# A change to a kernel

A Trainium2 kernel in raw Bass. Each change is traced through the code before it is run; then its result is given, and at the end why.

## The inputs

From the reference program:

~~~python
D_MODEL = 1024
BATCH = 1
SEQ = 512
DEPTH = 1
NSA_HEADS = 8
NSA_KV_GROUPS = 2
NSA_HPG = NSA_HEADS // NSA_KV_GROUPS
NSA_HEAD_DIM = 64
N_NSA_BRANCH = 3
CMP_LEN = 32
CMP_STRIDE = 16
CMP_HIDDEN = 128
SLC_LEN = 64
SLC_TOPK = 16
WINDOW = 512
Q_BLOCK = 128
FORCE_SCORE = 1.0e4
GLA_HEADS = 4
GLA_DK = 64
GLA_DV = 128
GLA_GATE_RANK = 16
GLA_GATE_TAU = 16.0
GLA_CHUNK = 64
ROPE_THETA = 500000.0
ROPE_DIM = NSA_HEAD_DIM // 4
D_FF = (8 * D_MODEL + 3 * 256 - 1) // (3 * 256) * 256
EPS = 1e-6
NEG_INF = -1e30
NSA_Q_COLS = NSA_HEADS * NSA_HEAD_DIM
NSA_KV_COLS = N_NSA_BRANCH * 2 * NSA_KV_GROUPS * NSA_HEAD_DIM
NSA_GATE_COLS = NSA_HEADS * N_NSA_BRANCH
GLA_QK_COLS = GLA_HEADS * GLA_DK
GLA_V_COLS = GLA_HEADS * GLA_DV
MERGE_COLS = 2 * D_MODEL
IN_COLS = NSA_Q_COLS + NSA_KV_COLS + NSA_GATE_COLS + 2 * GLA_QK_COLS + 2 * GLA_V_COLS + GLA_GATE_RANK + MERGE_COLS
DEPTH_2 = 4
N_MIXERS = 3
N_MLA_LAYERS = (DEPTH_2 + 2) // 3
N_SWA_LAYERS = (DEPTH_2 + 1) // 3
def setup_inputs(seed=0):
    out = dict(first_inputs(seed))
    for name, value in second_inputs(seed + 1).items():
        if name != "x":
            out[name + "_2"] = value
    return out
def setup_inputs(seed=0):
    import zlib
    import numpy as np
    out = dict(_drawn_inputs(seed))
    spreads = {}
    factors = {'norm_mix': 3.541,
     'cmp_pe_k': 8.0,
     'cmp_pe_v': 3.364,
     'gla_gate_b': 3.56,
     'gla_norm': 7.549,
     'norm_ffn': 4.023,
     'norm_final': 2.828,
     'mla_q_norm_2': 8.0,
     'mla_kv_norm_2': 8.0,
     'swa_sinks_2': 8.0}
    for name, (base, spread) in spreads.items():
        noise = np.random.default_rng([zlib.crc32(name.encode()), seed]).standard_normal(out[name].shape)
        drawn = base * np.exp(spread * noise) if base else spread * noise
        out[name] = jnp.asarray(drawn.astype(out[name].dtype))
    for name, factor in factors.items():
        out[name] = (out[name] * factor).astype(out[name].dtype)
    return out
~~~

## The kernel

This version passes the check below. Parts that the changes do not touch are left out, as marked.

~~~python
import numpy as np
import concourse.bass as bass
from concourse import mybir
from contextlib import ExitStack
F = mybir.dt.float32
R = mybir.dt.float32r
B16 = mybir.dt.bfloat16
I32 = mybir.dt.int32
ALU = mybir.AluOpType
ACT = mybir.ActivationFunctionType
AX = mybir.AxisListType
mult, add, sub = ALU.mult, ALU.add, ALU.subtract
T = 512
# ... lines 14 to 33 left out
def tile(i):
    return slice(128 * i, 128 * i + 128)
def half(h):
    return slice(64 * (h % 2), 64 * (h % 2) + 64)
# ... lines 38 to 50 left out
    def next(self, *key):
        self.n += self.by
        if key and not self.counted:
            self.values[key] = self.n
        return (self.sem, self.by)
    def now(self):
        return (self.sem, self.n)
    def at(self, *key):
        return (self.sem, self.values[key] if self.counted else self.values.get(key, 0))
# ... lines 60 to 62 left out
    def wait_ge(self, *events):
        for sem, value in events:
            if value > self.seen.get(sem.name, 0):
                self.raw.wait_ge(sem, value)
                self.seen[sem.name] = value
def paced_steps(n, jobs, slots, score, value, after=lambda p: [], gates=False):
# ... lines 69 to 88 left out
    for p in range(n):
# ... lines 90 to 104 left out
        if p + 2 < n:
            before(after(p + 2))
            fill(p)
    return steps + ([("out", n - 1)] if gates else [])
def program(nc, A, out):
    top = ExitStack()
    with top:
# ... lines 112 to 114 left out
        def alloc(cm, name, shape, dt=F, side="left"):
            names[name] = names.get(name, 0) + 1
            return cm.enter_context(nc.sbuf_tensor(f"{name}_{names[name]}", shape, dt, side=side))
        XT = (alloc(top, "XTh", [128, 8, T], R), alloc(top, "XTl", [128, 8, T], R))
        Wh = [alloc(top, "Wh", [128, PIECE], R) for i in range(W_SLOTS)]
        Wl = [alloc(top, "Wl", [128, PIECE], R) for i in range(W_SLOTS)]
# ... lines 121 to 125 left out
        PS = [top.enter_context(nc.psum_tensor(f"PS{i}", [128, 512], F)) for i in range(8)]
        IDN = CST[:, C_ID:C_ID + 128]
        x_in = A["x"].rearrange("o (i p) d -> p (o i) d", p=128)
        def attention(cm, depth=2):
            return [alloc(cm, "P", [128, 2, 1280]) for _ in range(depth)], alloc(cm, "PT", [128, 2, 1280]), alloc(cm, "sm", [128, 24])
        def splits(cm, name, shape, **k):
            return [alloc(cm, name + "hl"[i], shape, R, **k) for i in range(2)]
        with ExitStack() as cm:
            H0 = alloc(cm, "H", [128, 2, D])
            LR, GW2 = alloc(cm, "LR", [16, T]), alloc(cm, "W2", [16, 256])
            WARM, ONES, ROW = alloc(cm, "warm", [128, T], B16), alloc(cm, "ones", [128, 128]), alloc(cm, "row", [128, D])
        with ExitStack() as cm:
            OB, OA = splits(cm, "OB", [128, 4, T]), splits(cm, "OA", [128, 4, T])
            with ExitStack() as c1:
                QR, QT = alloc(c1, "QR", [128, 4, T]), alloc(c1, "QT", [128, 4, T])
                KV = alloc(c1, "KV", [128, NT, T])
                KS = [alloc(c1, "KS", [128, T]) for _ in range(2)]
# ... lines 143 to 145 left out
                with ExitStack() as c2:
                    def new(name, shape):
                        return alloc(c2, name, shape, side="right")
                    GQ, GK = new("GQ", [128, 2, T]), new("GK", [128, 2, T])
# ... lines 150 to 154 left out
                    GC, S, Z, EX, T1 = (new(n, [128, T])[:, :] for n in ("C", "S", "Z", "EX", "T1"))
# ... lines 156 to 160 left out
                    with ExitStack() as c3:
                        Q4 = alloc(c3, "qn", [128, NT, T])
# ... lines 163 to 169 left out
                CT = [alloc(c1, "CT", [32, T]) for _ in range(2)]
                cmp_sm = alloc(c1, "cs", [128, 24])
                NB = [alloc(c1, "nb", [128, T]) for _ in range(7)]
            with ExitStack() as c1:
                MT = splits(c1, "MT", [128, 8, T])
                MG = [alloc(c1, "sg", [128, T]) for _ in range(2)]
# ... lines 176 to 182 left out
        def GF(f):
            return NB[f][:, :] if f < 7 else GB[:, 1, 0:T]
        def split(x):
            return x.rearrange("p (h c) -> p h c", h=2)
        with ExitStack() as cm:
            FS = splits(cm, "FS", [128, 7, PAIRS, 256])
            HT = [t.rearrange("p f q t -> p (f q t)")[:, 0:4 * T].rearrange("p (f t) -> p f t", t=T) for t in FS]
            SG = [alloc(cm, "sg", [128, T]) for _ in range(2)]
            HF, SF = (alloc(cm, n, [128, 4, 256]) for n in ("hf", "sf"))
            WP, W13 = alloc(cm, "WP", [128, PAIRS, 2, D]), alloc(cm, "W13", [128, PAIRS, 2, T])
            W4 = alloc(cm, "W4", [128, PAIRS, T])
            H2 = WP[:, 0, :, :]
        with ExitStack() as cm:
            CQ, CK = splits(cm, "CQ", [128, 3, T]), splits(cm, "CK", [128, 2, T])
            m_GT = alloc(cm, "GT", [128, 8, T])
            m_QT, m_KT = alloc(cm, "QT", [128, T]), alloc(cm, "KT", [128, T])
            QRT, KRT = alloc(cm, "QRT", [128, 8, T]), alloc(cm, "KRT", [128, T])
            m_V = alloc(cm, "V", [128, NT, D])
# ... lines 201 to 205 left out
            with ExitStack() as c1:
                QRn = alloc(c1, "QRn", [128, NT, T])
                RT = alloc(c1, "RT", [128, 2, 16, 16])
            m_att = attention(cm)
        with ExitStack() as cm:
            s_QT, s_KT = alloc(cm, "QT", [128, 8, T]), alloc(cm, "KT", [128, 4, T])
            s_V, s_GT = alloc(cm, "V", [128, NT, 256]), alloc(cm, "GT", [128, 8, T])
            SB = [alloc(cm, "SB", [128, 2, T]) for _ in range(2)]
            s_P = [[alloc(cm, "P", [128, 2, T]) for _ in range(2)] for _ in range(2)]
            s_PT = [alloc(cm, "PT", [128, 7, 128]) for _ in range(2)]
# ... lines 216 to 222 stand in the diff
                FZ, FT, FC = (alloc(c1, n, [32, T]) for n in ("FZ", "FT", "FC"))
                FB, FP = alloc(c1, "FB", [32, 1]), alloc(c1, "FP", [32, T], B16)
            f_att = attention(cm)
        GT = {"mla0": m_GT, "swa": s_GT, "fox": f_GT, "mla1": m_GT}
        before = {"mix": "n0", "ffn": "mix", "mla0": "ffn", "swa": "mla0", "fox": "swa", "mla1": "fox"}
        rms = {"n0": H0, "mix": H1, "ffn": None}
        gla_steps = [("scan", 0)]
        beside = {0: ["gv0", "gv1", "gv2", "gv3", "q0", "q1", "q2", "q3", "qr kv0", "kv1"],
# ... lines 231 to 261 left out
        psum_full = signal("psum_full")
        scores_full, turned_full, values_full = signal("scores_full"), signal("turned_full"), signal("values_full")
        by_act, by_dve, by_pool = signal("by_act"), signal("by_dve"), signal("by_pool")
# ... lines 265 to 269 left out
        decay_in = [signal(f"decay_in{p}", 16) for p in range(8)]
        row_zero, row_in = signal("row_zero"), signal("row_in", 16)
        stored = [signal(f"stored{i}", 16) for i in range(NT)]
        signals = [*decay_in, row_zero, row_in, cst_in, *x_loaded, *x_again, *gain_in, *raw_in, *pair_in, weight_hi, weight_lo, weight_used, psum_full, scores_full,
                   turned_full, values_full, by_act, by_dve, by_pool, *gla_in, *cmp_in, mask_in, sink_in, bias_in, *norm_in, *stored]
        pieces, used, bank, due = [], {}, {}, {}
# ... lines 276 to 295 left out
        def tensor(raw):
# ... lines 297 to 304 left out
            def done(signal, *key):
                if not signal.counted:
                    due[signal, key] = min(count[0] + AHEAD + (key[:2] == ("swa", 1)) + 2 * (key == ("fu", 21)), len(used) + W_SLOTS)
# ... lines 308 to 335 left out
            def proj_T(key, src, rhs, ready, *readers):
                i, n, kts = columns(src)
                b = take(key)
                e.wait_ge(weight_lo.at(i), *free(b), *ready)
                for a in range(kts):
                    ins = mm3(PS[b][0:n, :], part(i, a, n), pair(rhs, ALL, a, ALL), a == 0, a == kts - 1)
                ins.then_inc(*done(psum_full, *key))
                used[i] = psum_full.now()
                give(b, *readers)
# ... lines 345 to 407 left out
            def turn_tile(s, i):
                H = rms.get(s)
                src = X[:, i, :] if H is None else H[:, i % 2, :]
                for c in range(2):
                    b = take(("xt", s, i, c))
                    e.wait_ge(by_dve.at("normed", s, i, c), *free(b), cst_in.at("all"))
# ... lines 414 to 447 left out
            def scores(s, p, products, ready):
                bs = {(u, i): take(("score", s, p, u, i)) for i in (1, 2, 3) for u in range(2)}
                places = {(u, i): (bs[u, HOST[i]], c0) for u, i, c0 in SCORES}
                for n, (operands, order) in enumerate(products):
                    last = {(u, HOST[i]): (u, i) for u, i in order} if n == len(products) - 1 else {}
                    for u, i in order:
                        b, c0 = places[u, i]
                        cols = 128 * (i + 1)
                        ends = last.get((u, HOST[i])) == (u, i)
                        e.wait_ge(*free(b), *ready)
                        ins = pe.matmul(PS[b][:, c0:c0 + cols], *operands(u, i, cols), start=n == 0 and i != 0, stop=ends)
                        if ends:
                            ins.then_inc(*done(scores_full, s, p, u, HOST[i]))
                for (u, i), b in bs.items():
                    give(b, (by_act, ("exp", s, p, u, LAST[i])))
            paired = [(u, i) for i in (1, 2, 0, 3) for u in range(2)]
# ... lines 464 to 488 left out
            e.wait_ge(by_dve.at("ones"), row_in.at("all"))
# ... lines 490 to 521 left out
            for nm, c in (("gq", 0), ("ga", 0), ("ga", 1), ("gk", 0), ("gq", 1), ("gk", 1)):
                if nm == "ga":
                    b = take(("ga", c))
                    e.wait_ge(*free(b), gla_in[0].at("all"), by_act.at("lr"))
# ... lines 526 to 536 left out
            def nsa_job(name):
# ... lines 538 to 559 left out
                elif name in ("ck", "cv"):
# ... lines 561 to 563 left out
                    e.wait_ge(cmp_in[j].at("all"), *free(b))
# ... lines 565 to 593 left out
                elif name == "co":
                    for j in range(2):
                        for g in range(2):
                            b = take(("co", j, g))
                            e.wait_ge(by_dve.at("hc", j, 1), cmp_in[j].at("all"), *free(b))
# ... lines 599 to 674 left out
            P, PT, _ = n_att
# ... lines 676 to 762 left out
            for c, (f0, n) in enumerate(CHUNKS):
                for f in range(f0, f0 + n):
                    if f >= 2:
# ... lines 766 to 771 left out
                        proj_T(("fg", f), wg[:, :, tile(f)], XT, [normed("mix", 3)], (by_act, ("fg", f)))
                        proj_T(("fu", f), wu[:, :, tile(f)], XT, [normed("mix", 3)], (by_dve, ("fu", f)))
# ... lines 774 to 777 left out
            def mla(li):
                s = f"mla{li}"
                x_ready = normed(before[s], 3)
                w = by_rows(A["mla_w_in_2"][li])
                P, PT, _ = m_att
                first_N(s, (s, "ca"), w[:, :, 0:336], 336, by_dve)
                proj_N((s, "cb"), cut(w[:, :, 336:672], 336), 336, XT, lambda t: [x_ready], by_dve)
# ... lines 785 to 793 left out
                def prep(x):
                    hs = (2 * x, 2 * x + 1)
                    proj_T((s, "pq", x), [(w_q[:, :, h, 0:64], 64 * j) for j, h in enumerate(hs)], CQ, c_ready, (by_act, (s, "pq", x)))
                    proj_T((s, "pk", x), [(w_kv[:, :, h, 0:64], 64 * j) for j, h in enumerate(hs)], CK, c_ready, (by_dve, (s, "pk", x)))
# ... lines 798 to 818 left out
                def nope(u, i, n):
                    return m_QT[half(u), tile(i)], m_KT[half(u), 0:n]
# ... lines 821 to 825 left out
                for kind, x in mla_steps:
# ... lines 827 to 830 left out
                    elif kind == "score":
                        scores(s, x, [(nope, paired), (turned_part(x), paired)], [by_act.at(s, "pq", x), by_dve.at(s, "pk", x), by_dve.at(s, "ckr"), by_act.at(s, "qt", 3), by_dve.at(s, "qt", 3)])
# ... lines 833 to 839 left out
                outproj(s, by_rows(A["mla_w_out_2"][li]), XT, lambda a: [by_dve.at(s, "out", a)], turned=li == 0)
            mla(0)
            s, x_ready = "swa", [normed("mla0", 3)]
            w = by_rows(A["swa_w_in_2"][0])
            first_T("swa", [((s, "k0"), w[:, :, 1024:1152], [(by_dve, (s, "k0"))])]
                    + [((s, f"q{f}"), w[:, :, tile(f)], [(by_act, (s, f"q{f}"))]) for f in range(3)])
            for kind, x in swa_steps:
                if kind == "job":
                    if x[0] == "g":
                        gate(s, int(x[1]), w[:, :, 1536:2560])
                    elif x[0] == "q":
                        proj_T((s, x), w[:, :, tile(int(x[1]))], XT, x_ready, (by_act, (s, x)))
                    elif x == "v":
                        proj_N((s, "v"), cut(w[:, :, 1280:1536], 256), 256, XT, lambda t: x_ready, by_dve)
                    else:
                        proj_T((s, x), w[:, :, 1152:1280], XT, x_ready, (by_dve, (s, x)))
                elif kind == "score":
                    for t in range(2):
                        bs = [take(("score", s, x, u, t)) for u in range(2)]
                        for i in (2 * t, 2 * t + 1):
                            lo = max(0, i - 1)
                            c0 = 256 * (i % 2)
                            for u, b in enumerate(bs):
                                e.wait_ge(*free(b), by_dve.at(s, f"k{x // 4}"), by_act.at(s, f"q{x}"))
                                ins = pe.matmul(PS[b][:, c0 + (128 if i == 0 else 0):c0 + 256], s_QT[half(u), x, tile(i)],
                                                s_KT[half(u), x // 2, 128 * lo:128 * i + 128], start=True, stop=True)
                                if i % 2:
                                    ins.then_inc(*done(scores_full, s, x, u, t))
# ... lines 868 to 877 left out
                elif kind == "value":
                    b = take((s, "o", x))
                    e.wait_ge(by_act.at("turned", s, x, 1, 0), by_dve.at("turned", s, x, 1, 1), *free(b), by_dve.at(s, "v", 3))
                    for i in range(NT):
                        js = [j for j in (i - 1, i) if j >= 0]
                        for j in js:
                            for u in range(2):
                                ins = pe.matmul(PS[b][half(u), tile(i)], s_V[:, j, 64 * (x // 2):64 * (x // 2) + 64],
                                                s_PT[u][:, BANDS.index((j, i)), :], start=j == js[0], stop=j == i)
                    ins.then_inc(*done(values_full, s, x))
                    give(b, (by_dve, (s, "o", x)))
            outproj(s, by_rows(A["swa_w_out_2"][0]), XT, lambda a: [by_dve.at("swa", "out", a)])
            s, x_ready = "fox", [normed("swa", 3)]
# ... lines 891 to 897 stand in the diff
                    decay_loads[count[0]] = f - (x == "q1")
# ... lines 899 to 907 stand in the diff
                def operands(u, i, n):
                    r = 64 * (i in (0, 2)) + 32 * u
                    return CX[r:r + 6, x, 0, tile(i)], CX[r:r + 6, x, 1, 0:n]
                return operands
            fox_job("v0")
            for kind, x in fox_steps:
# ... lines 914 to 922 stand in the diff
                    b = take((s, "o", x))
                    e.wait_ge(by_dve.at(s, "v", x // 4, 3), *free(b))
                    values(s, x, PT, lambda u, j: f_V[:, j, 128 * x + 64 * u:128 * x + 64 * u + 64], PS[b], last=[])
                    give(b, (by_dve, (s, "o", x)))
            outproj(s, by_rows(A["fox_w_out_2"][0]), XT, lambda a: [by_dve.at("fox", "out", a)])
            mla(1)
        def scalar(raw):
# ... lines 930 to 932 left out
            def weights(signal, *key):
                rounded(due[signal, key])
            def rounded(n):
                while parts[0] < min(len(pieces), n):
# ... lines 937 to 941 left out
                    act.copy(Wh[i % W_SLOTS][:, 0:m], raw_of(i)[:, 0:m]).then_inc(*weight_hi.next(i))
                    parts[0] += 1
            def after(signal, *key):
                weights(signal, *key)
                e.wait_ge(signal.at(*key))
# ... lines 947 to 951 left out
            def square(s, i, c, ready):
# ... lines 953 to 956 left out
                elif i >= 2 and s != "ffn":
                    after(psum_full, "xt", s, i - 2, 1)
# ... lines 959 to 965 left out
            def turned_tile(s, i, wait=after):
                for c in range(2):
                    wait(psum_full, "xt", s, i, c)
                    ps = bank["xt", s, i, c][:, :].rearrange("p (j t) -> p j t", j=4)
                    act.copy(XT[0][:, 4 * c:4 * c + 4, tile(i)], ps).then_inc(*by_act.next("xt_hi", s, i, c))
# ... lines 971 to 973 left out
            def norm_tail(s):
                for i in range(NT):
                    st = ST[:, i, :]
                    after(psum_full, "y", s, i, 1)
# ... lines 978 to 993 left out
            def high(dst, src, *key):
                act.copy(dst, src).then_inc(*by_act.next(*key))
            def exps(s, p, Ps, sm):
                P = Ps[p % len(Ps)]
                for u, i, c0 in SCORES:
                    n = 128 * (i + 1)
                    if p >= len(Ps):
                        after(turned_full, s, p - len(Ps), 4)
                    weights(scores_full, s, p, u, HOST[i])
# ... lines 1003 to 1012 left out
            def turned(s, p, PT):
                for g in BY_ACT:
                    u = TURNS[g][0][0]
                    base, n = PLACE[TURNS[g][0][1]], 512
                    after(turned_full, s, p, g)
                    if p:
                        after(values_full, s, p - 1)
                    act.copy(PT[:, u, base:base + n], bank["turn", s, p, g][:, 0:n]).then_inc(*by_act.next("turned", s, p, g))
            def gate(s, f):
                after(psum_full, "g", s, f)
                act.activation(GT[s][:, f, :], bank["g", s, f][:, :], ACT.Tanh, scale=0.5).then_inc(*by_act.next("tanh", s, f))
            def gated(s, f):
                after(psum_full, "g", s, 7)
                weights(values_full, s, f)
                e.wait_ge(by_dve.at(s, "o", f))
                high(XT[0][:, f, :], GT[s][:, f, :], "out_hi", s, f)
# ... lines 1029 to 1036 left out
            e.wait_ge(row_zero.at("all"), by_dve.at("row"))
            act.dma_start(ROW[0:1, :], A["norm_mix"]).then_inc(*row_in.next("all"))
# ... lines 1039 to 1054 left out
            act.dma_start(GW2[:, :], A["gla_gate_w2"][0]).then_inc(*gla_in[0].next("all"))
            for c in range(2):
                act.dma_start(BC[:, c:c + 1], A["gla_gate_b"][0, tile(c)].rearrange("(p o) -> p o", o=1)).then_inc(*gla_in[1].next("all"))
            act.dma_start(GG[:, :], A["gla_norm"].broadcast_to([128, 128])).then_inc(*gla_in[2].next("all"))
            act.dma_start(MK[:, :, :], A["cst"][:, C_GLA:C_DIST].rearrange("p (m n) -> p m n", m=8)).then_inc(*gla_in[3].next("all"))
# ... lines 1060 to 1064 left out
            act.copy(LR[:, :], bank["lr",][32:48, :]).then_inc(*by_act.next("lr"))
# ... lines 1066 to 1068 left out
            for c in range(2):
                after(psum_full, "gq", c)
                act.mul(GQ[:, c, :], bank["gq", c][:, :], 0.125).then_inc(*by_act.next("gq", c))
                after(psum_full, "gk", c)
                act.copy(GK[:, c, :], bank["gk", c][:, :]).then_inc(*by_act.next("gk", c))
            for j, nm in enumerate("kv"):
                for g in range(2):
                    act.dma_start(PF[j][:, 64 * g:64 * g + 64], A[f"cmp_pe_{nm}"][0]).then_inc(*cmp_in[j].next("all"))
                act.dma_start(CW2[j][:, :], A[f"cmp_{nm}_w2"][0]).then_inc(*cmp_in[j].next("all"))
            act.dma_start(MC[:, :, :, :], A["cmask"].rearrange("p (u i n) -> p u i n", u=2, i=NT)).then_inc(*mask_in.next("all"))
            def nsa_job(name):
# ... lines 1080 to 1094 left out
                elif name in ("ck", "cv"):
# ... lines 1096 to 1098 left out
                    for u in range(2):
                        act.copy(KF8[64 * u:64 * u + 64, :, 35:67], bank["c", j][64:128, u:512:2].rearrange("p (q r) -> p r q", r=8)).then_inc(*by_act.next("c_in", j))
# ... lines 1101 to 1155 left out
            for kind, x in nsa_steps:
# ... lines 1157 to 1161 left out
                elif kind == "score":
                    a, c = x // 2, x % 2
                    if c == 0:
                        if a:
                            c_turn(a - 1)
                        weights(psum_full, "cmp", a)
# ... lines 1168 to 1174 left out
                elif kind == "value" and x % 2:
                    a = x // 2
                    after(values_full, "nsa", x)
# ... lines 1178 to 1185 left out
            for f in range(8):
                if f < 7:
                    tanhs(f + 1)
                weights(psum_full, "ua", f)
                e.wait_ge(by_dve.at("merged", f))
                act.mul(MT[0][:, f, :], MG[f % 2][:, :], 0.5).then_inc(*by_act.next("mt_hi", f))
                if f >= 4:
                    act.dma_start(X[:, f - 4, :], x_in[:, f - 4, :]).then_inc(*x_again[f - 4].next("all"))
# ... lines 1194 to 1198 left out
            for c, (f0, n) in enumerate(CHUNKS):
                for f in range(f0, f0 + n):
                    s, q = f % 2, (f - f0) // 2
                    after(psum_full, "fg", f)
# ... lines 1203 to 1205 left out
                    weights(psum_full, "fu", f)
# ... lines 1207 to 1217 left out
            def mla(li):
# ... lines 1219 to 1226 left out
                for i in range(NT):
                    for c0, n, j in ((0, 384, 0), (384, 256, 4)):
                        after(psum_full, s, "cb", i)
# ... lines 1230 to 1238 left out
                for i in range(NT):
                    after(psum_full, s, "ct", i)
# ... lines 1241 to 1243 left out
                after(psum_full, s, "ck1")
                high(CK[0][:, 1, :], bank[s, "ck1"][:, :], s, "ck1_hi")
                scale = 96.0 ** -0.5
                for i in range(NT):
                    after(psum_full, s, "qr", i)
                    act.mul(QRn[:, i, :], bank[s, "qr", i][:, :], scale).then_inc(*by_act.next(s, "qr", i))
                def prep(x):
                    after(psum_full, s, "pq", x)
                    if x:
                        after(scores_full, s, x - 1, 1, 3)
                    act.mul(m_QT[:, :], bank[s, "pq", x][:, :], scale).then_inc(*by_act.next(s, "pq", x))
# ... lines 1255 to 1257 left out
                for c in range(4):
                    after(psum_full, s, "qt", c)
                    for u in range(2):
                        high(QRT[half(u), 2 * c, :], bank[s, "qt", c][0:64, :], s, "qt", c)
# ... lines 1262 to 1276 left out
            mla(0)
            s = "swa"
            e.wait_ge(by_dve.at("normed", before[s], 3, 1))
            gains(s, A["ln_g_2"][1], A["ln_b_2"][1])
            new_stage(s)
            act.dma_start(SK[:, :], A["swa_sinks_2"].broadcast_to([128, 16])).then_inc(*sink_in.next("all"))
# ... lines 1283 to 1289 stand in the diff
                e.wait_ge(by_dve.at("max", s, x, u), sink_in.at("all"))
                for i in range(NT):
                    c = slice(256 * (i % 2), 256 * (i % 2) + 256)
                    act.activation(p[:, i // 2, c], SB[u][:, i // 2, c], ACT.Exp, bias=m[:, i:i + 1],
                                   accum_out=m[:, 4 + i:5 + i]).then_inc(*by_act.next())
                act.activation(m[:, 8:12], m[:, 0:4], ACT.Exp, bias=SK[:, 2 * x + u:2 * x + u + 1]).then_inc(*by_act.next("exp", s, x, u))
            for f in range(3):
                queries(s, f"q{f}", f)
            second = None
            for kind, x in swa_steps:
# ... lines 1300 to 1302 left out
                if kind == "job":
                    if x[0] == "g":
                        gate(s, int(x[1]))
                    elif x[0] == "q":
                        queries(s, x, int(x[1]))
# ... lines 1308 to 1310 left out
                elif kind == "score":
                    if x >= 2:
                        after(turned_full, s, x - 2, 1, 1)
                    banded(x, 0)
                    second = x
                elif kind == "turn":
                    for u in range(2):
                        after(turned_full, s, x, u, 0)
                        if x:
                            after(values_full, s, x - 1)
                        act.copy(s_PT[u][:, 0:4, :].rearrange("p a b -> p (a b)"), bank["turn", s, x, u, 0][:, 0:512]).then_inc(
# ... lines 1322 to 1325 left out
            norm_tail(s)
            s = "fox"
            P, PT, sm = f_att
            e.wait_ge(by_dve.at("normed", before[s], 3, 1))
            gains(s, A["ln_g_2"][2], A["ln_b_2"][2])
            new_stage(s)
# ... lines 1332 to 1344 stand in the diff
                    normalise(s, x, P, sm)
                elif kind == "turn":
                    turned(s, x, PT)
                elif kind == "out":
                    gated(s, x)
            logs()
            norm_tail(s)
            mla(1)
        def vector(raw):
# ... lines 1354 to 1412 left out
            def turned_tile(s, i):
                for c in range(2):
# ... lines 1415 to 1417 left out
                    ve.tensor_tensor(XT[1][:, cs, tile(i)], ps, XT[0][:, cs, tile(i)].bitcast(F), sub).then_inc(
                        *by_dve.next("xt", s, i, c))
            def residual(s, alpha, i, c, x_ready=None):
                cs = HALVES[c]
                e.wait_ge(psum_full.at("y", s, i, c), *([x_ready] if x_ready else []))
# ... lines 1423 to 1428 left out
            def norm_tail(s, alpha=ALPHA, x_ready=lambda i: None):
                for i in range(NT):
                    for c in range(1 if s == "mla1" and i >= 2 else 0, 2):
                        residual(s, alpha, i, c, x_ready(i))
# ... lines 1433 to 1436 left out
            def low(dst, src, hi, *key):
                ve.tensor_tensor(dst, src, hi.bitcast(F), sub).then_inc(*by_dve.next(*key))
            def copy(dst, src, *key):
                ve.tensor_copy(dst, src).then_inc(*by_dve.next(*key))
            def rope(x1, x2, o1, o2, cos, sin, t1, t2, *key):
# ... lines 1442 to 1447 left out
                ve.tensor_tensor(o1, o1, t1, sub).then_inc(*by_dve.next())
                ve.tensor_tensor(o2, o2, t2, add).then_inc(*by_dve.next(*key))
            def maxima(s, p, sm):
                for n, (u, i, c0) in enumerate(SCORES):
                    h = HOST[i]
                    if n == 0 or h != HOST[SCORES[n - 1][1]]:
                        for v in range(2):
                            e.wait_ge(scores_full.at(s, p, v, h))
# ... lines 1456 to 1507 left out
            e.wait_ge(cst_in.at("all"))
# ... lines 1509 to 1512 left out
            e.wait_ge(*[gla_in[j].at("all") for j in range(4)])
# ... lines 1514 to 1586 left out
            def differences(dp, li):
# ... lines 1588 to 1598 left out
                ve.tensor_tensor(e3[:, :, 0, :], middle, s3[:, :, 0, :], sub).then_inc(*by_dve.next())
                if m >= 64:
                    ve.tensor_copy(e3[:, :, 1, :], s3[:, :, 1, :]).then_inc(*by_dve.next("ex", dp, li))
                else:
                    ve.tensor_tensor(e3[:, :, 1, :], s3[:, :, 1, :], middle, sub).then_inc(*by_dve.next("ex", dp, li))
# ... lines 1604 to 1661 left out
            e.wait_ge(mask_in.at("all"))
# ... lines 1663 to 1707 left out
            for f in range(8):
# ... lines 1709 to 1717 left out
                ve.scalar_tensor_tensor(MT[1][:, f, :], ga, 0.5, MT[0][:, f, :].bitcast(F), mult, sub).then_inc(*by_dve.next("mt", f))
            norm_tail("mix", 1.0, lambda i: x_again[i].at("all"))
            turned_tile("mix", 3)
            for c, (f0, n) in enumerate(CHUNKS):
                for f in range(f0, f0 + n):
# ... lines 1723 to 1726 left out
                    if c == 3:
                        e.wait_ge(by_act.at("ht_hi", f))
                        low(HT[1][:, f - f0, :], hf, HT[0][:, f - f0, :], "ht", f)
                        continue
                    if s:
                        e.wait_ge(by_dve.now())
                        ve.tensor_tensor(SF[:, 0:2, :], HF[:, 0:4:3, :], HF[:, 1, :].unsqueeze(1).broadcast_to([128, 2, 256]), sub).then_inc(*by_dve.next())
                        e.wait_ge(by_dve.now())
                        ve.scalar_tensor_tensor(SF[:, 2, :], SF[:, 1, :], -1.0, HF[:, 0, :], mult, sub).then_inc(*by_dve.next())
                        e.wait_ge(by_dve.now())
                        ve.scalar_tensor_tensor(SF[:, 3, :], SF[:, 2, :], -1.0, HF[:, 2, :], mult, sub).then_inc(*by_dve.next("sf", c, q))
                        e.wait_ge(by_act.at("fs_hi", c, q))
                        low(FS[1][:, 0, q, :], HF[:, 0, :], FS[0][:, 0, q, :], "fs", c, q)
                        low(FS[1][:, 1:3, q, :], HF[:, 2:4, :], FS[0][:, 1:3, q, :], "fs", c, q)
                        low(FS[1][:, 3:7, q, :], SF[:, :, :], FS[0][:, 3:7, q, :], "fs", c, q)
                if c < 3:
                    for x in "ACEB":
                        for v in range(2):
                            e.wait_ge(psum_full.at("dn", c, x, v), by_dve.now())
                            if x in "AB":
# ... lines 1747 to 1750 left out
                                ve.tensor_tensor(y, y, bank["dn", c, x, v][:, :].unsqueeze(1).broadcast_to([128, 2, 512]), sub).then_inc(*by_dve.next("dn", c, x, v))
                            else:
                                y = X[:, v + 2, HALVES[1]]
                                ve.tensor_tensor(y, y, bank["dn", c, x, v][:, :], sub).then_inc(*by_dve.next("dn", c, x, v))
                    e.wait_ge(by_dve.now())
                    for x, i, h, op in (("A2", 0, 0, add), ("C2", 0, 1, sub), ("E2", 2, 0, add)):
# ... lines 1757 to 1762 left out
            def rows(s, key, dst, n):
                for i in range(NT):
                    e.wait_ge(psum_full.at(*key, i))
                    copy(dst(i), bank[(*key, i)][:, 0:n], *key, i)
            def mla(li):
# ... lines 1768 to 1795 left out
                for i in range(NT):
                    ps = bank[s, "ct", i][:, :].rearrange("p (j t) -> p j t", j=4)
                    e.wait_ge(by_act.at(s, "ck_hi", i))
                    low(CQ[1][:, :, tile(i)], ps[:, 0:3, :], CQ[0][:, :, tile(i)], s, "cq", i)
                    low(CK[1][:, 0, tile(i)], ps[:, 3, :], CK[0][:, 0, tile(i)], s, "ck", i)
                e.wait_ge(by_act.at(s, "ck1_hi"))
                low(CK[1][:, 1, :], bank[s, "ck1"][:, :], CK[0][:, 1, :], s, "ck1")
                e.wait_ge(psum_full.at(s, "ckr"))
                for n in range(4):
                    copy(KRT[32 * n:32 * n + 32, :], bank[s, "ckr"][0:32, :], s, "ckr")
# ... lines 1806 to 1811 left out
                def prep(x):
                    e.wait_ge(psum_full.at(s, "pk", x))
                    if x:
                        e.wait_ge(scores_full.at(s, x - 1, 1, 3))
                    copy(m_KT[:, :], bank[s, "pk", x][:, :], s, "pk", x)
# ... lines 1817 to 1819 left out
                for c in range(4):
                    e.wait_ge(psum_full.at(s, "qt", c))
                    for u in range(2):
                        copy(QRT[half(u), 2 * c + 1, :], bank[s, "qt", c][64:128, :], s, "qt", c)
# ... lines 1824 to 1837 left out
                        gated(s, x)
                norm_tail(s)
            mla(0)
            s = "swa"
            turned_tile(before[s], 3)
            for u in range(2):
# ... lines 1844 to 1855 stand in the diff
                for t in range(2):
                    b = bank["score", s, x, u, t]
                    e.wait_ge(scores_full.at(s, x, u, t), sink_in.at("all"))
                    if t == 0:
                        for c0, c1, d0 in ((128, 256, 128), (256, 512, 0)):
                            ve.scalar_tensor_tensor(B[:, 0, c0:c1], DIST[:, d0:d0 + c1 - c0], -slope, b[:, c0:c1],
# ... lines 1862 to 1869 left out
                e.wait_ge(by_dve.now(), sink_in.at("all"))
                ve.tensor_scalar(m[:, 0:4], m[:, 0:4], SK[:, 2 * x + u:2 * x + u + 1], -1.0, ALU.max, mult).then_inc(
                    *by_dve.next("max", s, x, u))
            keys(s, "k0", 0)
            second = None
            for kind, x in swa_steps:
# ... lines 1876 to 1878 left out
                if kind == "job":
                    if x[0] == "g":
                        gate(s, int(x[1]))
                    elif x == "k1":
                        keys(s, x, 1)
# ... lines 1884 to 1899 left out
                elif kind == "turn":
                    for u in range(2):
# ... lines 1902 to 1904 left out
                        copy(s_PT[u][:, 4:7, :].rearrange("p a b -> p (a b)"), bank["turn", s, x, u, 1][:, 0:384], "turned", s, x, u, 1)
# ... lines 1906 to 1913 left out
            e.wait_ge(psum_full.at(s, "f"), bias_in.at("all"))
# ... lines 1915 to 1920 left out
            for k in range(3):
                e.wait_ge(by_dve.now())
                ve.tensor_copy(FP[:, :], FZ[:, :]).then_inc(*by_dve.next())
                e.wait_ge(by_dve.now())
                for j in range(2):
                    ve.tensor_scalar(CB[32 * k:32 * k + 32, j, :], FP[:, :], CST[0:32, C_FOX + 2 * j:C_FOX + 2 * j + 1],
                                     CST[0:32, C_FOX + 2 * j + 1:C_FOX + 2 * j + 2], mult, add).then_inc(*by_dve.next(s, "cb"))
                if k < 2:
# ... lines 1929 to 1941 stand in the diff
            for kind, x in fox_steps:
                if kind == "job":
                    fox_job(x)
                elif kind == "score":
                    maxima(s, x, sm)
# ... lines 1947 to 1956 left out
        def gpsimd(raw):
# ... lines 1958 to 1969 left out
            raw.memset(ROW[:, HALVES[0]], 0.0).then_inc(*row_zero.next("all"))
            for i, (srcs, n) in enumerate(pieces):
# ... lines 1972 to 1977 left out
                for q in range(parts):
                    cs = slice(m * q // parts, m * (q + 1) // parts)
                    ins = raw.tensor_tensor(l[:, cs], r[:, cs], h[:, cs].bitcast(F), sub)
                ins.then_inc(*weight_lo.next(i))
        def sync(raw):
            e = Engine(raw)
            raw.dma_start(X[:, 0, HALVES[1]], x_in[:, 0, HALVES[1]]).then_inc(*x_loaded[0].next("first"))
            raw.dma_start(CST[:, :], A["cst"][:, 0:C_GLA]).then_inc(*cst_in.next("all"))
            for i, (srcs, n) in enumerate(pieces):
                if 1 <= i < NT:
                    raw.dma_start(X[:, i, :], x_in[:, i, :]).then_inc(*x_loaded[i].next("first"))
                if i in decay_loads:
                    p = decay_loads[i]
                    e.wait_ge(by_dve.at("fox", "cb"))
                    for g in range(4):
                        raw.dma_start(CX[32 * g:32 * g + 6, p, :, :], CB[2 * p + g % 2:96:16, :, :]).then_inc(*decay_in[p].next("all"))
# ... lines 1994 to 2011 left out
            for i in range(NT):
                for c in range(2):
                    e.wait_ge(by_dve.at("normed", "mla1", i, c))
                    raw.dma_start(o_v[:, i, HALVES[c]], X[:, i, HALVES[c]]).then_inc(*stored[i].next("all"))
            for i in range(NT):
                e.wait_ge(stored[i].at("all"))
# ... lines 2018 to 2056 left out
_OUT = (1, T, D)
# ... lines 2058 to 2075 left out
~~~

## The check

Each version is built for the chip and then run in the instruction-level simulator with its race detector on. The run must end, and the outputs must be finite and agree with the reference within bounds. A version can fail by a data race, a semaphore race, a deadlock, NaN or inf, wrong values, a read of memory that it has not written, or a refusal by the build. The simulator fills memory that was never written with NaN and refuses most reads of bytes that still belong to an earlier tile.

## Change 1, to the kernel above

~~~diff
--- before.py
+++ after.py
@@ -216,7 +216,8 @@
             s_sm = [alloc(cm, "sm", [128, 20]) for _ in range(2)]
             SK, DIST = alloc(cm, "SK", [128, 16]), alloc(cm, "DIST", [128, 256])
         with ExitStack() as cm:
-            f_QT, f_KT = alloc(cm, "QT", [128, 8, T]), alloc(cm, "KT", [128, 8, T])
+            f_Q, f_K = (alloc(cm, n, [128, 2, 2, T], R) for n in ("QQ", "KK"))
+            f_KL = alloc(cm, "KL", [128, 2, T], R)
             f_V, f_GT = alloc(cm, "V", [128, NT, D]), alloc(cm, "GT", [128, 8, T])
             CB, CX = alloc(cm, "CB", [96, 2, T], B16), alloc(cm, "CX", [128, 8, 2, T], B16)
             with ExitStack() as c1:
@@ -891,7 +892,8 @@
             w = by_rows(A["fox_w_in_2"][0])
             P, PT, _ = f_att
             first_T("fox", [((s, "f"), [(w[:, :, 3072:3088], 0), (w[:, :, 3072:3184], 16)], [(by_dve, (s, "f"))]),
-                            ((s, "q0"), w[:, :, 0:128], [(by_act, (s, "q0"))]), ((s, "k0"), w[:, :, 1024:1152], [(by_dve, (s, "k0"))])])
+                            ((s, "q0"), w[:, :, 0:128], [(by_act, (s, "q0")), (by_dve, (s, "q0"))]),
+                            ((s, "k0"), w[:, :, 1024:1152], [(by_act, (s, "k0")), (by_dve, (s, "k0"))])])
             def fox_job(x):
                 f = int(x[1])
                 if x == "k1" or x[0] == "q":
@@ -899,9 +901,9 @@
                 if x[0] == "g":
                     gate(s, f, w[:, :, 3088:4112])
                 elif x[0] == "q":
-                    proj_T((s, x), w[:, :, tile(f)], XT, x_ready, (by_act, (s, x)))
+                    proj_T((s, x), w[:, :, tile(f)], XT, x_ready, (by_act, (s, x)), (by_dve, (s, x)))
                 elif x[0] == "k":
-                    proj_T((s, x), w[:, :, 1024 + 128 * f:1152 + 128 * f], XT, x_ready, (by_dve, (s, x)))
+                    proj_T((s, x), w[:, :, 1024 + 128 * f:1152 + 128 * f], XT, x_ready, (by_act, (s, x)), (by_dve, (s, x)))
                 else:
                     proj_N((s, "v", f), cut(w[:, :, 2048 + 512 * f:2560 + 512 * f], 512), 512, XT, lambda t: x_ready, by_dve)
             def decay_part(x):
@@ -914,9 +916,10 @@
                 if kind == "job":
                     fox_job(x)
                 elif kind == "score":
-                    scores(s, x, [(lambda u, i, n: (f_QT[half(u), x, tile(i)], f_KT[half(u), x, 0:n]), paired),
+                    scores(s, x, [(lambda u, i, n: (f_Q[:, x % 2, u, tile(i)], f_K[:, x % 2, u, 0:n]), paired),
+                                  (lambda u, i, n: (f_Q[half(u), x % 2, u, tile(i)], f_KL[half(u), x % 2, 0:n]), paired),
                                   (decay_part(x), paired)],
-                           [by_act.at(s, f"q{x}"), by_dve.at(s, f"k{x}"), decay_in[x].at("all")])
+                           [by_act.at(s, f"q{x}"), by_act.at(s, f"k{x}"), by_dve.at(s, f"q{x}"), by_dve.at(s, f"k{x}"), decay_in[x].at("all")])
                 elif kind == "turn":
                     turn(s, x, P)
                 elif kind == "value":
@@ -1283,7 +1286,7 @@
             act.dma_start(DIST[:, :], A["cst"][:, C_DIST:C_END]).then_inc(*sink_in.next("all"))
             def queries(s, x, f):
                 after(psum_full, s, x)
-                act.mul((s_QT if s == "swa" else f_QT)[:, f, :], bank[s, x][:, :], 0.125).then_inc(*by_act.next(s, x))
+                act.mul(s_QT[:, f, :], bank[s, x][:, :], 0.125).then_inc(*by_act.next(s, x))
             def banded(x, u):
                 m, p = s_sm[u], s_P[x % 2][u]
                 weights(scores_full, s, x, u, 1)
@@ -1332,13 +1335,24 @@
             for j in range(2):
                 act.dma_start(FB[16 * j:16 * j + 16, :], A["fox_b_f_2"].rearrange("o h -> h o")).then_inc(*bias_in.next("all"))
             abs_log((s, "f"), FZ[:, :], FT[:, :])
-            queries(s, "q0", 0)
+            def halves(x):
+                f = int(x[1])
+                if f >= 2:
+                    after(scores_full, s, f - 2, 1, 3)
+                after(psum_full, s, x)
+                for u in range(2):
+                    if x[0] == "q":
+                        act.mul(f_Q[half(u), f % 2, u, :], bank[s, x][half(u), :], 0.125).then_inc(*by_act.next(s, x))
+                    else:
+                        act.copy(f_K[half(1 - u), f % 2, u, :], bank[s, x][half(u), :]).then_inc(*by_act.next(s, x))
+            halves("q0")
+            halves("k0")
             for kind, x in fox_steps:
                 if kind == "job":
                     if x[0] == "g":
                         gate(s, int(x[1]))
-                    elif x[0] == "q":
-                        queries(s, x, int(x[1]))
+                    elif x[0] in "qk":
+                        halves(x)
                 elif kind == "score":
                     exps(s, x, P, sm)
                 elif kind == "norm":
@@ -1844,12 +1858,9 @@
                 ve.memset(SB[u][:, 0, 0:128], -1e30).then_inc(*by_dve.next())
             def keys(s, x, f):
                 e.wait_ge(psum_full.at(s, x))
-                if s == "swa":
-                    for g in range(2):
-                        for u in range(2):
-                            copy(s_KT[half(u), 2 * f + g, :], bank[s, x][half(g), :], s, x)
-                else:
-                    copy(f_KT[:, f, :], bank[s, x][:, :], s, x)
+                for g in range(2):
+                    for u in range(2):
+                        copy(s_KT[half(u), 2 * f + g, :], bank[s, x][half(g), :], s, x)
             def biased(x, u):
                 B, m = SB[u], s_sm[u]
                 slope = 2.0 ** (-0.5 * (2 * x + u + 1))
@@ -1929,13 +1940,31 @@
                     ve.tensor_copy(FT[:, :], FP[:, :]).then_inc(*by_dve.next())
                     e.wait_ge(by_dve.now())
                     ve.tensor_tensor(FZ[:, :], FZ[:, :], FT[:, :], sub).then_inc(*by_dve.next())
-            keys(s, "k0", 0)
+            def halves(x):
+                f = int(x[1])
+                b = bank[s, x]
+                if x[0] == "q":
+                    e.wait_ge(by_act.at(s, x))
+                    for u in range(2):
+                        ve.scalar_tensor_tensor(f_Q[half(1 - u), f % 2, u, :], b[half(u), :], 0.125, f_Q[half(u), f % 2, u, :].bitcast(F),
+                                                mult, sub).then_inc(*by_dve.next(s, x))
+                else:
+                    e.wait_ge(psum_full.at(s, x))
+                    if f >= 2:
+                        e.wait_ge(scores_full.at(s, f - 2, 1, 3))
+                    for u in range(2):
+                        copy(f_K[half(u), f % 2, u, :], b[half(u), :], s, x, "hi")
+                    e.wait_ge(by_dve.now())
+                    for u in range(2):
+                        low(f_KL[half(u), f % 2, :], b[half(u), :], f_K[half(u), f % 2, u, :], s, x)
+            halves("q0")
+            halves("k0")
             def fox_job(x):
                 f = int(x[1])
                 if x[0] == "g":
                     gate(s, f)
-                elif x[0] == "k":
-                    keys(s, x, f)
+                elif x[0] in "qk":
+                    halves(x)
                 elif x[0] == "v":
                     rows(s, (s, "v", f), lambda i: f_V[:, i, 512 * f:512 * f + 512], 512)
             fox_job("v0")
~~~

### Trace

1. The diff, hunk by hunk.
 - Allocation: `f_QT` and `f_KT` ([128, 8, T], F) go. `f_Q` and `f_K` ([128, 2, 2, T], R) and `f_KL` ([128, 2, T], R) come: two slots by `x % 2`, and in `f_Q` and `f_K` a plane per head `u`.
 - Tensor queue: the PSUM banks of fox `q*` and `k*` now list both `by_act` and `by_dve` as readers.
 - Scores: three products instead of two, with waits on both engines for both q and k.
 - Scalar queue: `queries` serves swa only. A new `halves` writes qh into `f_Q[half(u)]` and kh into `f_K[half(1 - u)]`.
 - Vector queue: `keys` serves swa only. A new `halves` writes ql into `f_Q[half(1 - u)]`, kh into `f_K[half(u)]` and kl into `f_KL[half(u)]`.

2. Space. Per partition, the removed tensors took 2 × 8 × 512 × 4 = 32,768 bytes. The new ones take 8,192 + 8,192 + 4,096 = 20,480. The stage shrinks by 12,288 bytes, so no overflow arises here. CB, CX and the later tensors move down. Their first writes still follow work gated by swa's normalisation: `x_ready = [normed("swa", 3)]` for the projections, and `e.wait_ge(by_dve.at("normed", before[s], 3, 1))` on the scalar queue.

3. Arithmetic. For u = 0, `f_Q` holds qh of head 0 in partitions 0–63 and ql in 64–127. `f_K` plane 0 holds kh in both halves: the vector copy fills 0–63 and the scalar copy fills 64–127. The 128-row product is therefore qh·kh + ql·kh. The second product, on `half(u)`, is qh·kl. Only ql·kl is lost, which is tiny. For u = 1 the halves swap consistently. The q scale 0.125 enters both qh and ql, since `mult, sub` gives 0.125·b − qh. The values are right.

4. Are all 128 rows written before the first matmul? The score waits name `by_act` q and k and `by_dve` q and k. Each key is incremented twice, and `values[key] = self.n` keeps the later count. `low` uses key `(s, x)`, which comes after the copies keyed `"hi"`, so `by_dve.at(s, "k0")` covers the copies too. No row is left as NaN.

5. Accumulation flags. `start=n == 0 and i != 0` still marks only the first product, and `ends` fires only at `n == len(products) - 1`, now n = 2. The i = 0 block shares a bank with a larger i and follows both i = 1 and i = 2 in `paired`, so its columns find cleared bits and overwrite. Products 1 and 2 then add.

6. Row tiles in one bank. Product 1 uses all 128 rows. Product 2 uses rows 64u to 64u + 63, and a bank belongs to one u, so there is one row tile per bank. The decay product uses r = 64·(i in (0, 2)) + 32u. The move from half rows to decay rows existed before. The product added ahead of it leaves that move as it was.

7. Slot reuse. For x = 2, slot 0 was read by scores 0. Scalar `halves` waits `after(scores_full, s, f - 2, 1, 3)`. The last matmul in `paired` is (3, u = 1), and the Trainium skill's TensorEngine page says matmuls complete in program order, so this covers all of scores 0. Vector k waits on the same event. Vector q waits on `by_act.at(s, x)`, which comes after the scalar wait. For x = 7 the same holds with scores 5.

8. Could that wait deadlock? It needs q(f) to be queued so that scores f − 2 can still be reached. `after` first rounds the weights due, so the scalar engine does not starve the tensor queue. The full step list is left out, so no cycle can be shown.

9. Operand legality. `scalar_tensor_tensor` has one PSUM input and one SBUF input, both on `half(u)`, and its output is on the other half. Moving halves between input and output already occurs in `copy(QRT[half(u), 2 * c + 1, :], bank[s, "qt", c][64:128, :], …)`. The R tiles are written as R by both engines. No refusal is visible.

10. PSUM reads of a q bank. Scalar reads after `psum_full`. Vector starts only after `e.wait_ge(by_act.at(s, x))`, whose value is the second scalar `mul`. The two engines are ordered.

11. PSUM reads of a k bank. Scalar: `after(psum_full, s, x)`, then `act.copy(f_K[half(1 - u), …], bank[s, x][half(u), :])`. Vector: `e.wait_ge(psum_full.at(s, x))`, then `copy(f_K[half(u), …], b[half(u), :], s, x, "hi")`, then `low(…, b[half(u), :], …)`. Is there a wait between the two engines? The vector k branch names only `psum_full`, `scores_full` and `by_dve.now()`. The scalar k branch names only `scores_full` and `psum_full`. For k0, vector has passed `by_act` q0, which comes before the scalar copies of k0 and so does not cover them.

12. Does that matter for two reads? The Trainium skill's PSUM page says that a ScalarE read against a VectorE read of one bank and 32-partition quadrant at one time raises PSUM_COLLISION and mostly returns wrong data. Here both engines read partitions 0–63 and then 64–127 of the same bank, with nothing ordering them, for each of k0 to k7. The visible `qt` code reads one bank from both engines but on `[0:64]` and `[64:128]`, different quadrants; `ct` waits on `ck_hi`. The new k path does neither. In time, k0's scalar copies may finish while vector is still on q0, so a timing-based check could miss it; an order-based check would not.

13. Bank release. `give` lists both readers, so the next matmul into the bank waits for both. The fault is confined to the two readers.

14. Ranking. Values, initialisation, slot reuse and space close. The unordered same-quadrant reads of the k banks by the scalar and vector engines remain, first for k0. The forecast is a PSUM bank conflict. The doubt is whether the detector counts two reads as one; if it does not, the version should pass.

Verdict before the run: it fails with a data race (chance of passing: 46 in 100).

### Result

The version failed with a data race.

~~~text
PsumBankConflict: PSUM bank conflict (core 0): DVE READ(PS2) and the earlier Activation READ(PS2) both use PSUM bank 2, partitions 0-31, and nothing orders them: the earlier instruction is Activation instruction #939 and engine DVE is only synchronized with Activation instructions through #938.
Prior Instruction I-11906 : ACT TensorCopy wait:S[psum_full]>=376 out=[dt.float32r@KK_1_set+131072:[[2048, 64], [1, 512]]] in=[dt.float32@PS2_set:[[512, 64], [1, 512]]]  update:S[by_act]++1
Current Instruction I-15434 : DVE TensorCopy wait:S[psum_full]>=376 out=[dt.float32r@KK_1_set:[[2048, 64], [1, 512]]] in=[dt.float32@PS2_set:[[512, 64], [1, 512]]]  update:S[by_dve]++1
~~~

## Trying a fix

Steps 11 and 12 found this: DVE's first "hi" copy for k0 reads PS2, partitions 0-31, against Activation #939, the scalar copy for k0. Both wait only for psum_full 376, while DVE knows Activation through #938. The vector k branch needs by_act's k count, for k0 to k7.

~~~diff
--- before.py
+++ after.py
@@ -1950,5 +1950,5 @@
                                                 mult, sub).then_inc(*by_dve.next(s, x))
                 else:
-                    e.wait_ge(psum_full.at(s, x))
+                    e.wait_ge(by_act.at(s, x))
                     if f >= 2:
                         e.wait_ge(scores_full.at(s, f - 2, 1, 3))
~~~

The awaited count is that of the second scalar copy, so both scalar reads end before the vector reads begin, as in the q branch. The scalar queue waited for psum_full first, so the projection is covered. Both engines walk fox_steps in one order, and the scalar k branch awaits no vector work, so the new wait alone adds no visible cycle. The waits on scores f - 2 against left-out job placement remain the main risk; no space changes. Chance of passing: 80 in 100.

The patched version passed the check.

The run confirms that the wait orders both scalar reads before the vector reads; it was not run on a chip. The patch cures the fault. It gives up the overlap of the two engines' reads, including that of different halves, which was harmless. "Awaits no vector work" holds only for direct waits: from `k2` on, the branch awaits scores that wait for `by_dve.at(s, f"k{x}")`. The job placement rests on left-out lines.

## Why change 1 failed

The rule comes from the checker's message, and the Trainium skill's PSUM page agrees: two engines may not be in one bank and quadrant unordered, reads included. Before the change each fox `q` or `k` projection bank had one reading engine: `queries` read the `q` banks on the scalar queue and `keys` read the `k` banks on the vector queue.

A chip would be harmed when the reads overlap: the page measured ScalarE-read with VectorE-read raising PSUM_COLLISION on 20 of 20 executes, with mostly wrong data. This kernel on a chip: not run.

The trace in hindsight. The forecast was right. Step 11 decided it, and step 12 supplied the rule that two reads also collide.

Step 12's "for each of k0 to k7" goes beyond what the message shows, which is one pair. For the later keys it rests on the shared branch and on waits between jobs, some of which stand in left-out lines. Step 8's queue order also rests on such lines.

The result settles step 14's doubt: the detector does count two reads. The patched version meets no deadlock with the slot wait of step 8, which it keeps.

To carry over. When a change makes both ScalarE and VectorE read one PSUM bank after the same matmul signal, look for a wait between the two engines wherever their partitions share a quadrant: listing both as readers orders only the next matmul, and two reads collide too.
